# A change to a kernel

A Trainium2 kernel in raw Bass. Each change is traced through the code before it is run; then its result is given, and at the end why.

## The inputs

From the reference program:

~~~python
D_MODEL = 1024
BATCH = 1
SEQ = 512
DEPTH = 1
DEC_BATCH = 8
DEC_SEQ = 1
PAST_LEN = 4096
PAGE_SIZE = 128
MIX_WIDTH = D_MODEL
LRU_WIDTH = MIX_WIDTH // 2
LRU_HEADS = 8
LRU_HEAD_DIM = LRU_WIDTH // LRU_HEADS
CONV_WIDTH = 4
LRU_C = 8.0
MLA_WIDTH = MIX_WIDTH - LRU_WIDTH
MLA_HEADS = 8
QK_NOPE_DIM = 64
QK_ROPE_DIM = 32
QK_HEAD_DIM = QK_NOPE_DIM + QK_ROPE_DIM
V_HEAD_DIM = MLA_WIDTH // MLA_HEADS
Q_LORA_RANK = 256
KV_LORA_RANK = 128
ROPE_THETA = 10000.0
ATTN_SCALE = QK_HEAD_DIM ** -0.5
D_FF = 2816
FFN_CONV_WIDTH = 3
Q_BLOCK = 128
EPS = 1e-6
IN_COLS = 2 * LRU_WIDTH + Q_LORA_RANK + KV_LORA_RANK + QK_ROPE_DIM
IN_SPLITS = (LRU_WIDTH, 2 * LRU_WIDTH, 2 * LRU_WIDTH + Q_LORA_RANK,
             2 * LRU_WIDTH + Q_LORA_RANK + KV_LORA_RANK)
kernel_name = 'hymba_rglru_mla_convffn_adaln_step'
~~~

The reference program's inputs, by name, type and shape:

~~~text
x_prompt: float32 [1, 512, 1024]
x_sample: float32 [8, 1, 1024]
cache_kv_latent: float32 [1, 320, 128, 128]
cache_k_rope: float32 [1, 320, 128, 32]
state_lru_h: float32 [1, 8, 512]
state_lru_conv: float32 [1, 8, 3, 512]
state_ffn_conv: float32 [1, 8, 2, 5632]
page_table: int32 [8, 32]
c_prompt: float32 [1, 1024]
c_sample: float32 [8, 1024]
w_ada: float32 [1, 1024, 6144]
b_ada: float32 [1, 6144]
norm1_g: float32 [1, 1024]
w_in: float32 [1, 1024, 1440]
lru_conv_w: float32 [1, 4, 512]
lru_conv_b: float32 [1, 512]
lru_w_a: float32 [1, 8, 64, 64]
lru_b_a: float32 [1, 512]
lru_w_x: float32 [1, 8, 64, 64]
lru_b_x: float32 [1, 512]
lru_lambda: float32 [1, 512]
q_lora_norm_g: float32 [1, 256]
w_uq: float32 [1, 256, 768]
q_nope_norm_g: float32 [1, 64]
q_rope_norm_g: float32 [1, 32]
kv_lora_norm_g: float32 [1, 128]
k_rope_norm_g: float32 [1, 32]
w_ukv: float32 [1, 128, 1024]
k_nope_norm_g: float32 [1, 64]
lru_out_norm_g: float32 [1, 512]
mla_out_norm_g: float32 [1, 512]
w_o: float32 [1, 1024, 1024]
norm2_g: float32 [1, 1024]
w_up: float32 [1, 1024, 5632]
ffn_conv_w: float32 [1, 3, 5632]
ffn_conv_b: float32 [1, 5632]
w_down: float32 [1, 2816, 1024]
~~~

## The kernel

This version passes the check below. Parts that the changes do not touch are left out, as marked.

~~~python
import math
from contextlib import ExitStack
import concourse.bass as bass
from concourse import mybir
F32 = mybir.dt.float32
FR = mybir.dt.float32r
I32 = mybir.dt.int32
ALU = mybir.AluOpType
ACT = mybir.ActivationFunctionType
AX = mybir.AxisListType
RMAX = bass.bass_isa.ReduceOp.max
P = 128
D = 1024
KT = D // P
NP, NS = 512, 8
T = NP + NS
H = T // 2
LT = 4
LW = LT * P
HEADS = 8
NOPE, ROPE, VD = 64, 32, 64
QK = NOPE + ROPE
KV = 128
QL = 256
IN = 2 * LW + QL + KV + ROPE
# ... lines 26 to 37 left out
for _name, _n in (("b_ada", 48), ("norm1_g", 8), ("lru_conv_w", 16), ("lru_conv_b", 4), ("lru_b_a", 4), ("lru_b_x", 4),
                  ("lru_lambda", 4), ("q_lora_norm_g", 2), ("kv_lora_norm_g", 1), ("lru_out_norm_g", 4),
# ... lines 40 to 45 left out
for _name, _n in (("ident", P), ("ones", P), ("blk", P), ("perm", QK), ("mask", P), ("spread", P), ("cos", T),
                  ("sin", T), ("tail", 1), ("quarter", 1), ("pick", HEADS), ("cosq", 5 * ROPE // 2), ("sinq", 5 * ROPE // 2)):
# ... lines 48 to 50 left out
def constants():
# ... lines 52 to 57 left out
    blk[NOPE:, NOPE:] = 1.0 / ROPE
    c[:QK, CC["blk"]:CC["blk"] + QK] = blk
    half = ROPE // 2
# ... lines 61 to 65 left out
    for j in range(4):
        for d in range(ROPE):
            c[NOPE + d, CC["spread"] + ROPE * j + d] = 1.0
    inv = (np.float32(10000.0) ** (-np.arange(0, ROPE, 2, dtype=np.float32) / np.float32(ROPE))).astype(np.float32)
    pos = np.concatenate([np.arange(NP), np.full(NS, PAGES * PAGE)]).astype(np.float32)
# ... lines 71 to 77 left out
    for a in range(5):
        turn = ang[:, P * a:P * a + P] if a < 4 else np.repeat(ang[:, NP:NP + 1], P, axis=1)
# ... lines 80 to 98 left out
class Steps:
    def __init__(self, eng, sem):
        self.eng, self.sem, self.n, self.base = eng, sem, 0, 0
    def did(self, ins):
        ins.then_inc(self.sem, 1)
        self.n += 1
        return self.base + self.n
    def need(self, v):
        self.eng.wait_ge(self.sem, v)
    def seq(self, ins):
        self.need(self.did(ins))
# ... lines 110 to 115 left out
J_XT = [2, 3, 4, 6, 7, 8, 10, 11]
J_ROW = [1, 15]
J_N1, J_STATE, J_PAR, J_FPAR = 5, 9, 12, 14
J_COL = [13, 16]
HIGH_BY_ACT = (1, 3, 5)
# ... lines 121 to 128 stand in the diff
        slot = 3 if name[0] == "r" else n % 3
# ... lines 130 to 138 stand in the diff
    return n % 4 + 4 * (USED[n % 4] + n // 4)
J_GATE = [J_IN[f"g{n}"] for n in range(8)]
J_WIN = {m: J_IN[f"w{n}"] for n, m in enumerate(WIN_ORDER)}
J_ROW += [J_IN[f"r{n}"] for n in range(2, 6)]
J_COL += [J_IN[f"c{n}"] for n in range(2, 6)]
J_NQ, J_NKV, J_QS, J_GR, J_WT, J_QST, J_QA, J_SPREAD, J_NLRU = [J_IN[name] for name in ("nq", "nkv", "qs", "gr", "wt", "qst", "qa", "spread", "nlru")]
J_KR = [J_IN["kr0"], J_IN["kr1"]]
J_LOUT = [J_IN[f"l{n}"] for n in range(7)]
# ... lines 147 to 154 left out
def unit_jobs():
# ... lines 156 to 160 left out
    return {x: n for n, x in enumerate(order)}
# ... lines 162 to 192 left out
def build(nc, t):
    with ExitStack() as ctx:
        def sb(name, shape, dt=F32):
            return ctx.enter_context(nc.sbuf_tensor(name, shape, dt))
        def parts_at(name, shape, at):
            size = 4 * math.prod(shape[1:])
            return [nc.alloc_sbuf_tensor_at(f"{name}_{part}", shape, FR, offset=at + n * size) for n, part in enumerate(("high", "low"))]
# ... lines 200 to 207 left out
        hT = sb("hT", [P, KT, T])
        sq = sb("sq", [P, KT, T])
        rs = sb("rs", [P, T])
# ... lines 211 to 223 left out
        RB = sb("RB", [P, RB_SIZE])
# ... lines 225 to 229 left out
        def pr(name, k=0, n=1, rows=(0, P)):
            return par[rows[0]:rows[1], ROWS[name] + k:ROWS[name] + k + n]
# ... lines 232 to 234 left out
        st_tok = RB[0:24, 7 * D:7 * D + LW]
        h0_tok = RB[0:NS, 7 * D + LW:8 * D]
# ... lines 237 to 242 left out
        XX = RB[:, 0:2092].rearrange("p (t n) -> p t n", t=LT)
        XC, TI, AA, TA, GG = [RB[:, n:n + LT * T].rearrange("p (t n) -> p t n", t=LT) for n in (2092, 4172, 6252, 9040, 11120)]
# ... lines 245 to 247 left out
        h04 = h0T[:, :].rearrange("p (t b) -> p t b", t=LT)
# ... lines 249 to 256 left out
        otok = sb("otok", [P, 5, 160])
        lout = sb("lout", [16, 2, LW])
# ... lines 259 to 261 left out
        OLR = sb("OLR", [P, NS, KV])
# ... lines 263 to 265 left out
        new_all = sb("newrow", [P, NS * (KV + ROPE)])
# ... lines 267 to 288 left out
        vtok = XX[:, :, 0:HEADS * VD]
# ... lines 290 to 295 left out
        lru_sq = hT[:, LT:KT, :]
# ... lines 297 to 300 left out
        gdiag, gq8 = d8_all[NOPE:QK, 0:ROPE], d8_all[0:NOPE, :].rearrange("p (h n) -> p h n", h=HEADS)
# ... lines 302 to 342 left out
        ps = [ctx.enter_context(nc.psum_tensor(f"ps{i}", [P, 2, 512], F32)) for i in range(4)]
        psum_full = [sem(f"psum_full{i}") for i in range(4)]
        psum_free = [sem(f"psum_free{i}") for i in range(4)]
        def halves(j, rows=(0, P)):
            return ps[j % 4][rows[0]:rows[1], :, 0:H]
        def flat(j):
            return ps[j % 4][:, :, :].rearrange("p a b -> p (a b)")
# ... lines 350 to 369 left out
        s_sq = sem("squares_done")
        s_rs = sem("rstd_done")
# ... lines 372 to 379 left out
        s_lrud = sem("lru_dve_done")
        s_sp = sem("softplus_done")
        s_g = sem("gelu_done")
        s_kr = sem("k_rope_done")
        s_ql = sem("q_latent_normed")
        s_kvn = sem("kv_latent_normed")
        s_mix = sem("mixed_done")
# ... lines 387 to 464 left out
        def full(eng, j, lap=0):
            eng.wait_ge(psum_full[j % 4], j // 4 + 1 + lap)
# ... lines 467 to 498 left out
        def _(sp):
# ... lines 500 to 505 left out
            def modulation(c, slot, done):
                n, q = c // 4, c % 4
                sp.dma_start(ring[:, slot, :, :], wa[:, 2 * q:2 * q + 2, D * n:D * n + D]).then_inc(done, 16)
# ... lines 509 to 511 left out
            wi = t["w_in"].rearrange("l (k p) n -> p (l k) n", p=P)
            def w_in(n):
                m = WIN_ORDER[n]
                at, w = (0, P) if m < 11 else (NOPE, ROPE)
                if n >= 3:
                    sp.wait_ge(s_wilo, n - 2)
                sp.dma_start(RA[:, n % 3, :, at:at + w], wi[:, :, P * m:P * m + w]).then_inc(s_win[n % 3], 16)
            def x_half(h):
                sp.dma_start(x_tok[:, :, D // 2 * h:D // 2 * h + D // 2], x3[:, :, D // 2 * h:D // 2 * h + D // 2]).then_inc(s_x[h], 16)
            for c in range(8):
# ... lines 522 to 527 left out
                if c == 5:
                    w_in(0)
                    w_in(1)
# ... lines 531 to 533 left out
            w_in(2)
# ... lines 535 to 537 left out
            for g, name in enumerate(("lru_w_a", "lru_w_x")):
# ... lines 539 to 545 left out
            for n, chunks in ((3, ()), (4, (2, 3)), (5, (4,)), (6, (5,)), (7, (6, 7)), (8, (8,)), (9, (9,)), (10, (10, 11)),
                              (11, (12,))):
                w_in(n)
# ... lines 549 to 557 left out
            for a in range(5):
                sp.wait_ge(psum_free[(J_LOUT[a]) % 4], free_value(J_LOUT[a]))
            sp.dma_start(t["o_kv_p"].rearrange("l b (a p) d -> p (l b a) d", p=P), otok[:, 0:4, 0:KV]).then_inc(s_out, 16)
            sp.dma_start(t["o_kr_p"].rearrange("l b (a p) d -> p (l b a) d", p=P), otok[:, 0:4, KV:KV + ROPE]).then_inc(s_out, 16)
            sp.dma_start(t["o_kv_s"].rearrange("l b s d -> (l b s) d"), otok[0:NS, 4, 0:KV]).then_inc(s_out, 16)
            sp.dma_start(t["o_kr_s"].rearrange("l b s d -> (l b s) d"), otok[0:NS, 4, KV:KV + ROPE]).then_inc(s_out, 16)
            for a in range(5, 7):
                sp.wait_ge(psum_free[(J_LOUT[a]) % 4], free_value(J_LOUT[a]))
            sp.dma_start(t["o_lru_h_p"].rearrange("l b w -> (l b) w"), lout[0:1, 0, :]).then_inc(s_out, 16)
            sp.dma_start(t["o_lru_h_s"].rearrange("l b w -> (l b) w"), lout[1:9, 0, :]).then_inc(s_out, 16)
            sp.dma_start(t["o_lru_conv_p"].rearrange("l b r w -> (l b r) w"), lout[0:3, 1, :]).then_inc(s_out, 16)
            sp.dma_start(t["o_lru_conv_s"][0, :, 2, :], lout[3:11, 1, :]).then_inc(s_out, 16)
            full(sp, J_COL[5])
            sp.dma_start(newrow[0:1, :, :], otok[0:NS, 4, :]).then_inc(s_new, 16)
# ... lines 572 to 618 left out
        def _(pool):
            nc.gpsimd.memset(BD[:, :, :, :], 0.0).then_inc(s_bdz, 1)
            def add_squares(first, n, squares, added):
                for k in range(1, n):
                    pool.wait_ge(s_sq, squares + k + 1)
                    if k > 1:
                        pool.wait_ge(s_nsum, added + k - 1)
                    nc.gpsimd.tensor_tensor(sq[:, first, :], sq[:, first, :], sq[:, first + k, :], ALU.add).then_inc(s_nsum, 1)
# ... lines 627 to 636 left out
            def fetch(dst, src, rows, done):
                nc.gpsimd.indirect_dma_start(dst.rearrange("p c d -> p (c d)"), None, src, bass.IndirectOffsetOnAxis(ap=rows, axis=0)).then_inc(done, 16)
# ... lines 639 to 654 left out
            def new_key(e, s):
                nc.gpsimd.tensor_copy(kr_[e][0:1, PAGES, :], newrow[0:1, s, KV:KV + ROPE]).then_inc(s_newc, 1)
            def new_latent(e, s):
                nc.gpsimd.tensor_copy(lat[e][0:1, PAGES, :], newrow[0:1, s, 0:KV]).then_inc(s_newc, 1)
            for n in range(2):
                new_key(n, n)
                new_latent(n, n)
            def low_latents(u, g):
                j = key_job(u, "t", g)
                pool.wait_ge(s_tT, NG * u + g + 1)
# ... lines 665 to 670 stand in the diff
                for g in range(NG):
                    if 0 < u < NS - 1 and g == 1:
                        kfull(pool, key_job(u - 1, "t", NG - 1))
                        cached_keys((u + 1) % 2, u + 1)
                        new_key((u + 1) % 2, u + 1)
# ... lines 676 to 684 left out
            pool.wait_ge(s_rs, 7)
            for k in range(KT // 2, KT):
                nc.gpsimd.tensor_tensor(h2[:, k, 0:NP], xT[:, k, 0:NP], rs[:, 0:NP], ALU.mult).then_inc(s_hq, 1)
            with pool.Fori(0, FT // 2) as i:
                for e in range(2):
                    for g in range(2):
                        pool.wait_ge(psum_free[(up_job(2 * e + g)) % 4], free_value(up_job(2 * e + g), i))
                        nc.gpsimd.tensor_copy(UT[:, bass.ds(FT * g + 2 * i + e, 1), :], UU[e][:, g, NP:UW]).then_inc(s_ut, 1)
        @block.tensor
        def _(pe):
# ... lines 695 to 697 left out
            def both(j, lhsT, src, start, stop, rows=(0, P), lap=0):
                for h in range(2):
                    last = mm(ps[j % 4][rows[0]:rows[1], h, 0:H], lhsT, src[:, h * H:(h + 1) * H], start=start, stop=stop)
                return last
            def keep_busy(scratch, n):
                for _ in range(n):
                    mm(scratch, ones, cst[:, 0:2 * P], start=True, stop=True)
            spare = ps[3][:, 1, 0:2 * P]
# ... lines 706 to 710 left out
            def turn_x(k):
# ... lines 712 to 717 left out
                tr(flat(j)[:, NP:T], xs_tok[:, P * k:P * k + P], NS).then_inc(psum_full[j % 4], 1)
# ... lines 719 to 729 left out
            def later_chunk(c):
                mod_chunk(2 + c // 4, c % 4, (s_ada2[c % 2], 16 * (c // 2 + 1)))
# ... lines 732 to 738 left out
            def norm_sum(j, n, base, first=0):
                claim(pe, j)
                for k in range(n):
                    pe.wait_ge(s_sq, base + k + 1)
                    last = both(j, ones, sq[:, first + k, :], k == 0, k == n - 1)
# ... lines 744 to 779 left out
            keep_busy(spare, 5)
            mod_columns(1)
            keep_busy(spare, 4)
            def three(j, wH, wL, m, srcH, srcL, k, first, final):
                for n, (w, src) in enumerate(((wH, srcH), (wH, srcL), (wL, srcH))):
                    last = both(j, w[:, m, :], src[:, k, :], first and n == 0, final and n == 2)
                return last
            def w_in(n):
                m = WIN_ORDER[n]
                j = J_WIN[m]
                claim(pe, j)
                pe.wait_ge(s_wilo, n + 1)
                for k in range(KT):
                    if n == 0:
                        pe.wait_ge(s_hlo, k + 1)
                    last = three(j, wiH[:, n % 2, :, :], wiL[:, n % 2, :, :], k, hH, h1L, k, k == 0, k == KT - 1)
                last.then_inc(psum_full[j % 4], 1)
            for n, chunks in ((0, (0, 1)), (1, (2,)), (2, (3,)), (3, (4, 5)), (4, (6,))):
                w_in(n)
                for c in chunks:
                    later_chunk(c)
            mod_columns(2)
            w_in(5)
            later_chunk(7)
# ... lines 804 to 813 left out
            mm(flat(J_GR)[:, 0:ROPE], ones[NOPE:QK, :], gdiag, start=True, stop=True).then_inc(psum_full[J_GR % 4], 1)
# ... lines 815 to 819 left out
            w_in(6)
            later_chunk(8)
            later_chunk(9)
            norm_sum(J_NQ, 2, KT)
            w_in(7)
            later_chunk(10)
            mod_columns(3)
            norm_sum(J_NKV, 1, KT + 2, 2)
            w_in(8)
            later_chunk(11)
# ... lines 830 to 833 left out
            pe.wait_ge(s_sq, KT + 4)
            both(j, C("blk", QK, R)[:, NOPE:QK], sq[NOPE:QK, 3, :], True, True, R).then_inc(psum_full[j % 4], 1)
            w_in(9)
            later_chunk(12)
            later_chunk(13)
# ... lines 839 to 846 left out
            def keys_and_values(a):
                j = J_KV[a]
                claim(pe, j)
                mm(flat(j)[:, 0:512], kvT[:, P * a:P * a + P], wkn[:, :], start=True, stop=True)
                mm(flat(j)[:, 512:1024], kvT[:, P * a:P * a + P], wv, start=True, stop=True).then_inc(psum_full[j % 4], 1)
# ... lines 852 to 854 left out
            for k in range(2):
                for g in range(4):
                    last = mm(flat(J_QS)[32 * g:32 * g + 32, 0:2 * QK], qlT[:, k, NP:NP + 32], WQ[:, k, 2 * QK * g:2 * QK * g + 2 * QK],
                              start=(k == 0), stop=(k == 1))
            last.then_inc(psum_full[J_QS % 4], 1)
            j = J_KR[1]
            claim(pe, j)
# ... lines 862 to 905 stand in the diff
            for h in range(HEADS):
                last = mm(flat(J_QA)[:, NS * h:NS * h + NS], keyT[0:NOPE, P * h:P * h + P], gq8[:, h, :], start=True, stop=True)
# ... lines 908 to 913 stand in the diff
                pe.wait_ge(s_sq, KT + 4 + k + 1)
                last = both(j, ones, lru_sq[:, k, :], k == 0, k == LT - 1)
            last.then_inc(psum_full[j % 4], 1)
            def kclaim(j):
                if j < 3:
# ... lines 919 to 980 left out
            def pv(u):
# ... lines 982 to 984 left out
                mm(bank("pv")[:, KV:KV + HEADS], ones, pd[e], start=True, stop=True)
                for n in range(KTILES):
                    r = GROUP * (n % 4)
                    last = mm(bank("pv")[r:r + GROUP, 0:KV], snd_all[e][:, HEADS * n:HEADS * n + GROUP], lat[e][:, n, :], start=(n < 4), stop=(n >= KTILES - 4))
# ... lines 989 to 1003 left out
            def unit(u):
# ... lines 1005 to 1007 left out
                for g in range(NG):
# ... lines 1009 to 1014 left out
                    for n in range(GT[g]):
# ... lines 1016 to 1021 left out
                        for i, (a, b) in enumerate(products):
# ... lines 1023 to 1049 left out
            keep_busy(kflat(2)[:, 0:2 * P], 6)
# ... lines 1051 to 1057 left out
            keep_busy(ps[0][:, 0, 0:2 * P], 8)
            turn_max(NS)
            spread_max(NS)
            keep_busy(ps[0][:, 0, 0:2 * P], 3)
# ... lines 1062 to 1068 left out
            def out_projection(m, ks):
# ... lines 1070 to 1073 left out
                for k in ks:
                    if m == 0:
                        pe.wait_ge(s_mlo, k + 1)
                    for n, (w, src) in enumerate(((woH, mixed_high), (woH, mixed_low), (woL, mixed_high))):
# ... lines 1078 to 1097 left out
            pe.wait_ge(s_sq, 2 * KT + 12)
# ... lines 1099 to 1101 left out
            keep_busy(flat(j)[:, 768:1024], 4)
# ... lines 1103 to 1107 left out
            keep_busy(flat(up_job(0))[:, 0:2 * P], 8)
# ... lines 1109 to 1119 left out
            for m in range(KT):
                j = J_DOWN[m]
                claim(pe, j)
                for k in range(FT):
                    for n, (a, b) in enumerate(PIECES):
# ... lines 1125 to 1148 left out
        def _(act):
# ... lines 1150 to 1152 left out
            def rstd(j, width, rows=(0, P), lap=0, dst=None):
                full(act, j, lap)
                dst = rs[rows[0]:rows[1], :] if dst is None else dst
# ... lines 1156 to 1165 left out
            for k in range(KT):
                j = J_XT[k]
                act.wait_ge(psum_free[j % 4], free_value(j))
                A(sq[:, k, :], xT[:, k, :], ACT.Square).then_inc(s_sq, 1)
# ... lines 1170 to 1174 left out
            rstd(J_N1, D).then_inc(s_rs, 1)
# ... lines 1176 to 1178 left out
            for k in range(KT):
                act.wait_ge(s_hp, k + 1)
                A(h1[:, k, 0:NP], h1[:, k, 0:NP], ACT.Identity, bias=modT[:, k, 0:1], scale=gmod[:, k, 0:1]).then_inc(s_h, 1)
# ... lines 1182 to 1189 left out
            def latent(m, dst):
# ... lines 1191 to 1195 left out
                A(sq[rows[0]:rows[1], m - 8, :], dst, ACT.Square).then_inc(s_sq, 1)
# ... lines 1197 to 1200 left out
            for g, dst in ((0, TA), (1, TI)):
# ... lines 1202 to 1211 left out
            for k in range(LT):
                v = st.did(A(AA[:, k, :], TA[:, k, :], ACT.Exp, bias=small[:, 32 + k:33 + k], scale=small[:, 32 + k:33 + k]))
            st.need(v)
            for k in range(LT):
                A(TA[:, k, :], TA[:, k, :], ACT.Tanh, bias=small[:, 28 + k:29 + k], scale=small[:, 28 + k:29 + k]).then_inc(s_ta, 1)
# ... lines 1217 to 1219 left out
            rstd(J_NQ, QL, dst=sq[:, 0, :]).then_inc(s_rs, 1)
            latent(11, krT[NOPE:QK, :])
            in_high(9)
            rstd(J_NKV, KV, dst=sq[:, 1, :]).then_inc(s_rs, 1)
            act.wait_ge(s_tiny, 1)
            st.did(A(sq[:, 4:8, :], TA[:, :, :], ACT.Ln, bias=1.0))
            st.seq(A(TA[:, :, :], TA[:, :, :], ACT.Ln))
            act.sem_inc(s_lru, 1)
            def gate_branch(k):
                j = J_WIN[LT + k]
                full(act, j)
                A(two(GG[:, k, :]), halves(j), ACT.Copy).then_inc(psum_free[j % 4], 1)
            gate_branch(0)
            in_high(10)
            rstd(J_KR[0], 1, (NOPE, QK), dst=sq[NOPE:QK, 2, :]).then_inc(s_rs, 1)
            act.wait_ge(s_tiny, 2)
            A(TA[:, :, :], TA[:, :, :], ACT.Exp, scale=0.5).then_inc(s_lru, 1)
            gate_branch(1)
            in_high(11)
            def prep_squares(j, dst, w):
                full(act, j)
                A(dst[:, 0:w], flat(j)[:, 0:w], ACT.Square).then_inc(s_psq, 1)
            def prep_rstd(i, w):
                r = rr[(i + 1) % 2][:, 0:w]
                act.wait_ge(s_prd, i + 1)
                st.seq(A(r, r, ACT.Ln, bias=epsc, scale=1.0 / NOPE))
                A(r, r, ACT.Exp, scale=-0.5).then_inc(s_prs, 1)
            prep_squares(J_QS, qs_sq, 2 * QK)
            prep_rstd(0, 4)
            prep_squares(J_Q[0], query_sq, HEADS * QK)
            prep_rstd(1, 2 * HEADS)
            prep_squares(J_Q[1], query_sq, HEADS * QK)
            prep_rstd(2, 2 * HEADS)
            gate_branch(2)
            prep_squares(J_Q[2], query_sq, HEADS * QK)
            prep_rstd(3, 2 * HEADS)
            prep_squares(J_Q[3], query_sq, HEADS * QK)
            prep_rstd(4, 2 * HEADS)
# ... lines 1258 to 1281 stand in the diff
                A(ssd[e], ssd[e], ACT.Ln, bias=epsc, scale=1.0 / NOPE).then_inc(s_act2, 1)
                act.wait_ge(s_act2, u)
                A(ssd[e], ssd[e], ACT.Exp, scale=-0.5).then_inc(s_drs, 1)
            def probs(u):
                e = (u - 1) % 2
# ... lines 1287 to 1309 left out
            def mixed(u):
                r = VD * (u % 2)
                bfull(act, "mix", u)
                out = hT[r:r + VD, LT + u // 2, 0:NP].rearrange("p (n q) -> p n q", n=4)
# ... lines 1314 to 1316 left out
            def unit(u):
                for g in range(NG):
# ... lines 1319 to 1322 left out
                    for n in range(GT[g]):
# ... lines 1324 to 1328 left out
                        A(sqd[c % 3].rearrange("p (h n) -> p h n", h=2), kslot(j)[:, :, 0:4 * NOPE], ACT.Square).then_inc(s_sqd, 1)
# ... lines 1330 to 1350 left out
            full(act, J_LOUT[6])
# ... lines 1352 to 1363 left out
            act.wait_ge(s_mix, LT)
            for k in range(LT):
                A(mixed_high[k], hT[:, k, :], ACT.Copy).then_inc(s_mhi, 1)
# ... lines 1367 to 1370 left out
            for k in range(LT):
                A(sq[:, k, :], hT[:, LT + k, :], ACT.Square).then_inc(s_sq, 1)
            act.wait_ge(s_mix, LT)
            rstd(J_NMLA, LW).then_inc(s_rs, 1)
            for k in range(LT, KT):
                act.wait_ge(s_mix, k + 1)
                A(mixed_high[k], hT[:, k, :], ACT.Copy).then_inc(s_mhi, 1)
# ... lines 1378 to 1382 left out
            for k in range(KT):
# ... lines 1384 to 1386 left out
                A(sq[:, k, :], xT[:, k, :], ACT.Square).then_inc(s_sq, 1)
# ... lines 1388 to 1391 left out
            act.wait_ge(s_mix, 2 * LT)
            rstd(J_N2, D).then_inc(s_rs, 1)
            for k in range(KT):
# ... lines 1395 to 1398 left out
                A(h2[:, k, 0:NP], h2[:, k, 0:NP], ACT.Identity, bias=modT[:, 3 * KT + k, 0:1], scale=gmod[:, k, 0:1]).then_inc(s_h, 1)
# ... lines 1400 to 1447 left out
        def _(dve):
            V = nc.vector
            st = Steps(dve, s_dve)
            MUL, ADD, SUB = ALU.mult, ALU.add, ALU.subtract
            def copy_out(j, dst, src, ready=None):
                full(dve, j)
                V.tensor_copy(dst, src).then_inc(psum_free[j % 4], 1)
# ... lines 1455 to 1458 left out
            def mod_columns(n):
# ... lines 1460 to 1462 left out
                for b in range(2):
                    ins = V.tensor_tensor(modT[:, m + b:m + 8:2, :], turned[:, b, :, 0:9],
                                          pr("b_ada", m, 8)[:, b:8:2].unsqueeze(2).to_broadcast([P, 4, 9]), ADD)
                    st.did(ins) if b == 0 else ins.then_inc(psum_free[j % 4], 1)
                st.need(st.n)
            st.did(V.memset(small[:, 0:1], EPS))
            st.did(V.memset(small[:, 1:2], 0.0))
            st.did(V.memset(qscale, 1.0))
            st.did(V.memset(qlT[:, :, T:T + 24], 0.0))
# ... lines 1472 to 1474 left out
            V.scalar_tensor_tensor(cT[:, :, 0:9], gmod[:, :, :], 1.0, cT[:, :, 0:9], ADD, MUL).then_inc(psum_free[J_C % 4], 1)
            def add_square(k):
                dve.wait_ge(s_sq, k + 1)
                if k > 1:
                    dve.wait_ge(s_n1, k - 1)
                V.tensor_tensor(sq[:, 0, :], sq[:, 0, :], sq[:, k, :], ADD).then_inc(s_n1, 1)
# ... lines 1481 to 1491 left out
            st.did(V.tensor_copy(stT[:, :], flat(J_STATE)[:, 0:96]))
            V.tensor_copy(h0T[:, :], flat(J_STATE)[:, 96:128]).then_inc(psum_free[J_STATE % 4], 1)
            mod_columns(0)
            dve.wait_ge(s_rs, 1)
            for k in range(KT):
                V.tensor_tensor(h1[:, k, 0:NP], xT[:, k, 0:NP], rs[:, 0:NP], MUL).then_inc(s_hp, 1)
# ... lines 1498 to 1500 left out
            dec = h1[:, :, NP:T]
            v = st.did(V.tensor_tensor(dec, xT[:, :, NP:T], rs[:, NP:T].unsqueeze(1).to_broadcast([P, KT, NS]), MUL))
            mod_rows(1)
            mod_columns(1)
            st.need(v)
            for n in range(2):
                dve.wait_ge(psum_free[J_COL[n] % 4], free_value(J_COL[n]))
            V.scalar_tensor_tensor(gmod[:, :, :], modT[:, KT:2 * KT, :], 1.0,
                                   pr("norm1_g", 0, KT).unsqueeze(2).to_broadcast([P, KT, 9]), ADD, MUL).then_inc(s_gain, 1)
            dve.wait_ge(s_gain, 1)
            st.seq(V.tensor_tensor(dec, dec, gmod[:, :, 1:9], MUL))
            V.tensor_tensor(dec, dec, modT[:, 0:KT, 1:9], ADD).then_inc(s_dec, 1)
# ... lines 1513 to 1522 left out
            lam = pr("lru_lambda", 0, 4)
# ... lines 1524 to 1527 left out
            st.seq(V.tensor_scalar(acc, u, 2.0, None, ADD))
# ... lines 1529 to 1531 left out
            st.seq(V.tensor_scalar(acc, z2, 2.0 / 17, 2.0 / 15, MUL, ADD))
            for n in range(6, -1, -1):
                st.seq(V.tensor_tensor(acc, acc, z2, MUL))
                st.seq(V.tensor_scalar(acc, acc, 2.0 / (2 * n + 1), None, ADD))
            st.seq(V.tensor_tensor(acc, acc, z, MUL))
            st.seq(V.tensor_scalar(small[:, 36:40], small[:, 36:40], 0.0, None, ALU.max))
            st.seq(V.tensor_tensor(acc, acc, small[:, 36:40], ADD))
            st.did(V.tensor_scalar(small[:, 28:32], acc, 4.0, None, MUL))
            st.did(V.tensor_scalar(small[:, 32:36], acc, -4.0, None, MUL))
            v = st.did(V.tensor_scalar(small[:, 20:24], pr("lru_b_a", 0, 4), 0.5, None, MUL))
            st.need(v)
            V.tensor_scalar(small[:, 24:28], pr("lru_b_x", 0, 4), 0.5, None, MUL).then_inc(s_sp, 1)
            full(dve, J_WIN[0])
            pads = st.did(V.memset(XX[:, :, 0:3], 0.0))
            for k in range(LT):
                j = J_WIN[k]
                full(dve, j)
                V.tensor_copy(two(XX[:, k, 3:3 + T]), halves(j)).then_inc(psum_free[j % 4], 1)
                dve.wait_ge(psum_free[j % 4], free_value(j))
                if k == 0:
                    st.need(pads)
                for tap in range(4):
                    w = pr("lru_conv_w", 4 * tap + k)
                    x = XX[:, k, tap:tap + NP]
                    if tap == 0:
                        st.seq(V.tensor_scalar(XC[:, k, 0:NP], x, w, pr("lru_conv_b", k), MUL, ADD))
                    else:
                        st.seq(V.scalar_tensor_tensor(XC[:, k, 0:NP], x, w, XC[:, k, 0:NP], MUL, ADD))
                if k == 2:
                    mod_rows(2)
            dec, tmp = XC[:, :, NP:T], AA[:, :, 0:NS]
            for tap in range(4):
                w = pr("lru_conv_w", 4 * tap, 4).unsqueeze(2).to_broadcast([P, LT, NS])
                x = st4[:, :, :, tap] if tap < 3 else XX[:, :, 3 + NP:3 + T]
                st.seq(V.tensor_tensor(tmp, x, w, MUL))
                other = pr("lru_conv_b", 0, 4).unsqueeze(2).to_broadcast([P, LT, NS]) if tap == 0 else dec
                ins = V.tensor_tensor(dec, tmp, other, ADD)
# ... lines 1569 to 1574 left out
            st.did(V.tensor_tensor(qscale[0:NOPE, :], pr("gq", 0, 1, (0, NOPE)), pr("gk", 0, 1, (0, NOPE)), MUL))
            V.tensor_scalar(gdiag, C("ident", QK, (NOPE, QK))[:, NOPE:QK], pr("gq", 0, 1, (NOPE, QK)), None, MUL).then_inc(s_gdiag, 1)
            dve.wait_ge(s_cst, 16)
            dve.wait_ge(s_pt, 16)
            V.tensor_scalar(row_of[:, :], page_of[:, :], 4.0, C("quarter", 1), MUL, ADD).then_inc(s_row, 1)
            dve.wait_ge(s_row, 1)
            for n in range(2):
                V.tensor_scalar(half_of[:, n, :], row_of[:, :], 2.0, float(n), MUL, ADD).then_inc(s_row, 1)
            full(dve, J_GR)
            first, second = [flat(J_GR)[:, n:n + ROPE // 2].unsqueeze(1).to_broadcast([P, 5, ROPE // 2]) for n in (0, ROPE // 2)]
            cosq, sinq = [C(x, 5 * ROPE // 2).rearrange("p (a n) -> p a n", a=5) for x in ("cosq", "sinq")]
            st.did(V.tensor_tensor(CG[:, :, 0:ROPE // 2], cosq, first, MUL))
            st.did(V.tensor_tensor(CG[:, :, ROPE // 2:ROPE], cosq, second, MUL))
            st.did(V.scalar_tensor_tensor(SG[:, :, 0:ROPE // 2], sinq, -1.0, second, MUL, MUL))
            V.tensor_tensor(SG[:, :, ROPE // 2:ROPE], sinq, first, MUL).then_inc(psum_free[J_GR % 4], 1)
# ... lines 1590 to 1593 left out
            V.scalar_tensor_tensor(TI[:, :, :], TI[:, :, :], 1.0, XC[:, :, :], ADD, MUL).then_inc(s_xcd, 1)
            dve.wait_ge(s_ta, 4)
            V.tensor_scalar(TA[:, :, :], TA[:, :, :], 1e-18, None, ALU.max).then_inc(s_tiny, 1)
            dve.wait_ge(s_rs, 2)
            for k in range(2):
                V.scalar_tensor_tensor(qlT[:, k, 0:T], qlT[:, k, 0:T], pr("q_lora_norm_g", k), sq[:, 0, :], MUL, MUL).then_inc(s_ql, 1)
            mod_columns(3)
            dve.wait_ge(s_rs, 3)
            V.scalar_tensor_tensor(kvT[:, :], kvT[:, :], pr("kv_lora_norm_g"), sq[:, 1, :], MUL, MUL).then_inc(s_kvn, 1)
            dve.wait_ge(s_lru, 1)
            V.scalar_tensor_tensor(TA[:, :, :], TA[:, :, :], LN2, sq[:, 4:8, :], ADD, SUB).then_inc(s_tiny, 1)
            mod_rows(4)
            dve.wait_ge(s_rs, 4)
            R = (NOPE, QK)
            kr = krT[NOPE:QK, :]
            V.scalar_tensor_tensor(kr, kr, pr("gk", 0, 1, R), sq[NOPE:QK, 2, :], MUL, MUL).then_inc(s_kr, 1)
# ... lines 1610 to 1621 stand in the diff
                x = x[:, 0:heads * QK].rearrange("p (h d) -> p h d", d=QK)
                st.did(V.tensor_reduce(r[:, 0:heads], x[:, :, 0:NOPE], AX.X, ADD))
                st.seq(V.tensor_reduce(r[:, heads:2 * heads], x[:, :, NOPE:QK], AX.X, ADD))
                V.tensor_scalar(r[:, heads:2 * heads], r[:, heads:2 * heads], 2.0, None, MUL).then_inc(s_prd, 1)
            def prep_queries(i, j, dst, heads, a, done):
                r = rr[(i + 1) % 2]
                dve.wait_ge(s_prs, i + 1)
                src = flat(j)[:, 0:heads * QK].rearrange("p (h d) -> p h d", d=QK)
                dst = dst.rearrange("p (h d) -> p h d", d=QK)
                x = dst[:, :, NOPE:QK]
                V.tensor_tensor(x, src[:, :, NOPE:QK], r[:, heads:2 * heads].unsqueeze(2).to_broadcast([P, heads, ROPE]), MUL)
                st.did(V.tensor_tensor(dst[:, :, 0:NOPE], src[:, :, 0:NOPE], r[:, 0:heads].unsqueeze(2).to_broadcast([P, heads, NOPE]), MUL))
                st.need(st.n)
                dve.sem_inc(psum_free[j % 4], 1)
                ta, tb = [y[:, 0:heads * ROPE].rearrange("p (h d) -> p h d", d=ROPE) for y in ropes]
                h = ROPE // 2
                def table(y, n0, n1):
                    return y[:, a, n0:n1].unsqueeze(1).to_broadcast([P, heads, n1 - n0])
                st.did(V.tensor_tensor(ta, x, table(CG, 0, ROPE), MUL))
                st.did(V.tensor_tensor(tb[:, :, 0:h], x[:, :, h:ROPE], table(SG, 0, h), MUL))
                st.seq(V.tensor_tensor(tb[:, :, h:ROPE], x[:, :, 0:h], table(SG, h, ROPE), MUL))
                V.tensor_tensor(x, ta, tb, ADD).then_inc(done, 1)
# ... lines 1644 to 1646 left out
            dve.wait_ge(s_kr, 1)
            j = J_KR[1]
            full(dve, j)
            V.tensor_tensor(two(qrot[NOPE:QK, :]), halves(j, R), two(C("sin", T, R)), MUL).then_inc(psum_free[j % 4], 1)
            st.seq(V.tensor_tensor(kr, kr, C("cos", T, R), MUL))
            dve.wait_ge(psum_free[j % 4], free_value(j))
            V.tensor_tensor(kr, kr, qrot[NOPE:QK, :], ADD).then_inc(s_kr, 1)
            prep_queries(0, J_QS, qs, 2, 4, s_qs)
# ... lines 1655 to 1660 stand in the diff
                V.tensor_copy(kwH[:, e, :, 0:4 * NOPE], wk2).then_inc(s_kw, 1)
            dve.wait_ge(s_kw, 2)
            for e in range(2):
                V.tensor_tensor(kwL[:, e, :, 0:4 * NOPE], wk2, kwH[:, e, :, 0:4 * NOPE].bitcast(F32), SUB).then_inc(s_kw, 1)
            mod_columns(4)
# ... lines 1666 to 1668 left out
            dve.wait_ge(s_kr, 2)
            dve.wait_ge(s_qtok, 4)
            V.tensor_copy(headk[NOPE:QK, :], krT[NOPE:QK, 0:NP]).then_inc(s_krk, 1)
            def key_sums(a):
                dve.wait_ge(s_psq, 6 + a)
                V.tensor_reduce(rr[a % 2][:, 0:HEADS], key_sq[a % 2].rearrange("p (h d) -> p h d", d=NOPE), AX.X, ADD).then_inc(s_prd, 1)
            def prep_keys(a):
                j = J_KV[a]
                dve.wait_ge(s_prs, 6 + a)
                dve.wait_ge(s_vtok, a + 1)
                V.tensor_tensor(ktok[:, a, :].rearrange("p (h d) -> p h d", d=NOPE), flat(j)[:, 0:512].rearrange("p (h d) -> p h d", d=NOPE),
# ... lines 1680 to 1690 stand in the diff
                src = flat(J_QST)[0:QK, P * i:P * i + P].rearrange("p (g n) -> p g n", g=4)[:, :, 0:NS]
                V.tensor_scalar(gq8[:, i:HEADS:2, :], src[0:NOPE], qscale[0:NOPE, :], None, MUL).then_inc(s_qg, 1)
# ... lines 1693 to 1714 stand in the diff
            dve.wait_ge(s_bdz, 2)
            src = flat(J_SPREAD)[:, 0:NS * HEADS].rearrange("p (b h) -> p b h", b=NS)
            for n in range(4):
                rows = slice(ROPE * n, ROPE * n + ROPE)
                ins = V.tensor_copy(QBD[rows, :, n, :], src[rows, :, :])
                st.did(ins) if n < 3 else ins.then_inc(psum_free[J_SPREAD % 4], 1)
# ... lines 1721 to 1729 stand in the diff
                e = (u - 1) % 2
                dve.wait_ge(s_drs, u)
                kfree(dve, key_job(u - 1, "k", KTILES - 1))
                V.tensor_tensor(snd[e], snd[e], ssd[e], MUL).then_inc(s_sm, 1)
                dve.wait_ge(s_sm, 3 * u - 2)
                V.tensor_tensor(snd[e], snd[e], srd[e], ADD).then_inc(s_sm, 1)
                dve.wait_ge(s_sm, 3 * u - 1)
                last = snd[e][:, HEADS * PAGES:HEADS * KTILES]
                V.tensor_scalar(last, last, C("tail", 1), None, ADD).then_inc(s_sm, 1)
# ... lines 1739 to 1749 left out
            def prob_sums(u):
                e = (u - 1) % 2
                dve.wait_ge(s_dp, u)
                V.tensor_reduce(pd[e], snd[e].rearrange("p (c h) -> p h c", h=HEADS), AX.X, ADD).then_inc(s_pd, 1)
            def finish(u):
                bfull(dve, "pv", u)
                st.did(V.reciprocal(DEN[:, u - 1, :], bank("pv")[:, KV:KV + HEADS]))
                V.tensor_copy(OLR[:, u - 1, :], bank("pv")[:, 0:KV]).then_inc(is_free("pv"), 1)
# ... lines 1758 to 1763 left out
            def row_max(u, name, blocks):
                bfull(dve, name, u)
                at = 0
                for n in blocks:
                    w, c = P * (n + 1), PPOS[n]
                    d = bank(name)[:, at + P * n:at + w]
                    V.tensor_tensor(d, d, C("mask"), ADD).then_inc(s_msk, 1)
# ... lines 1771 to 1780 left out
            def turned_probs(u, name, blocks):
                bfull(dve, name, u)
                at = 0
                for n in blocks:
                    w = P * (n + 1)
                    ins = V.tensor_copy(hpt[:, 0:n + 1, P * n:P * n + P], bank(name)[:, at:at + w].rearrange("p (a n) -> p a n", n=P))
                    st.did(ins) if n != blocks[-1] else ins.then_inc(is_free(name), 1)
                    at += w
            def unit(u):
                for g in range(NG):
                    for n in range(GT[g]):
# ... lines 1792 to 1795 left out
                        V.tensor_reduce(ssd[e][:, HEADS * c:HEADS * c + HEADS], sqd[c % 3].rearrange("p (m d) -> p m d", d=NOPE),
                                        AX.X, ADD).then_inc(s_sqr, 1)
# ... lines 1798 to 1822 left out
                            turned_probs(u, "p3", (3,))
                        if (g, n) == (6, 3):
                            turned_probs(u, "p1", (1,))
                        if (g, n) == (6, 3) and u < NS - 1:
                            split_queries(u + 1)
# ... lines 1828 to 1833 stand in the diff
            head_max(NS)
            shift(NS)
            prob_sums(NS)
            def low_part(k):
                dve.wait_ge(s_mhi, k + 1)
                V.tensor_tensor(mixed_low[k], hT[:, k, :], mixed_high[k].bitcast(F32), SUB).then_inc(s_mlo, 1)
# ... lines 1840 to 1853 left out
            V.tensor_copy(hT[:, LT:KT, NP:T], flat(J_VP)[:, 0:LT * NS].rearrange("p (k n) -> p k n", n=NS)).then_inc(psum_free[J_VP % 4], 1)
            dve.wait_ge(s_rs, 6)
            for k in range(LT + 1):
                if k < LT:
                    V.scalar_tensor_tensor(hT[:, LT + k, :], hT[:, LT + k, :], pr("mla_out_norm_g", k), rs[:, :], MUL, MUL).then_inc(s_mix, 1)
                if k > 0:
                    low_part(LT + k - 1)
            def residual(j, m, gate, done, nth):
                g = modT[:, gate + m, 0:1]
                full(dve, j)
                b0, b1 = ps[j % 4][:, 0, 0:H], ps[j % 4][:, 1, 0:NP - H]
                V.tensor_tensor(d8[:, m, :], ps[j % 4][:, 1, NP - H:H], modT[:, gate + m, 1:9], MUL).then_inc(s_d8, 1)
                v = st.did(V.scalar_tensor_tensor(xT[:, m, 0:H], b0, g, xT[:, m, 0:H], MUL, ADD))
                V.scalar_tensor_tensor(xT[:, m, H:NP], b1, g, xT[:, m, H:NP], MUL, ADD).then_inc(psum_free[j % 4], 1)
                dve.wait_ge(s_d8, nth)
                st.need(v)
                dve.wait_ge(psum_free[j % 4], free_value(j))
                V.tensor_tensor(xT[:, m, NP:T], xT[:, m, NP:T], d8[:, m, :], ADD).then_inc(done, 1)
# ... lines 1872 to 1882 left out
            st.seq(V.tensor_scalar(gmod[:, :, :], modT[:, 4 * KT:5 * KT, :], 1.0, None, ADD))
            st.seq(V.tensor_tensor(gmod[:, :, :], gmod[:, :, :], pr("norm2_g", 0, KT).unsqueeze(2).to_broadcast([P, KT, 9]), MUL))
            dve.wait_ge(s_rs, 7)
            dec = h2[:, :, NP:T]
            for k in range(KT // 2):
                V.tensor_tensor(h2[:, k, 0:NP], xT[:, k, 0:NP], rs[:, 0:NP], MUL).then_inc(s_hp, 1)
                if k > 0:
                    st.need(st.n)
                if k == 0:
                    st.did(V.tensor_tensor(dec, xT[:, :, NP:T], rs[:, NP:T].unsqueeze(1).to_broadcast([P, KT, NS]), MUL))
                elif k == 1:
                    st.did(V.tensor_tensor(dec, dec, gmod[:, :, 1:9], MUL))
                elif k == 2:
                    st.seq(V.tensor_tensor(dec, dec, modT[:, 3 * KT:4 * KT, 1:9], ADD))
# ... lines 1897 to 1903 left out
            def down_low(m):
                for n, (a, b) in enumerate(PIECES):
# ... lines 1906 to 1908 left out
            def mlp(i, e, left):
# ... lines 1910 to 1914 left out
                for g in range(2):
# ... lines 1916 to 1920 left out
                    st.did(V.tensor_scalar(cv[:, 0:NP], u[:, 0:NP], w[0], w[3], MUL, ADD))
                    st.seq(V.tensor_scalar(cv[:, NP:T], fs[:, :, 0], w[0], w[3], MUL, ADD))
                    st.did(V.scalar_tensor_tensor(cv[:, 0:NP], u[:, 1:1 + NP], w[1], cv[:, 0:NP], MUL, ADD))
                    st.seq(V.scalar_tensor_tensor(cv[:, NP:T], fs[:, :, 1], w[1], cv[:, NP:T], MUL, ADD))
                    st.seq(V.scalar_tensor_tensor(cv[:, :], u[:, 2:2 + T], w[2], cv[:, :], MUL, ADD))
# ... lines 1926 to 1954 left out
_INS = ["x_prompt", "x_sample", "cache_kv_latent", "cache_k_rope", "state_lru_h", "state_lru_conv", "state_ffn_conv",
        "page_table", "c_prompt", "c_sample", "w_ada", "b_ada", "norm1_g", "w_in", "lru_conv_w", "lru_conv_b", "lru_w_a",
        "lru_b_a", "lru_w_x", "lru_b_x", "lru_lambda", "q_lora_norm_g", "w_uq", "q_nope_norm_g", "q_rope_norm_g",
        "kv_lora_norm_g", "k_rope_norm_g", "w_ukv", "k_nope_norm_g", "lru_out_norm_g", "mla_out_norm_g", "w_o", "norm2_g",
        "w_up", "ffn_conv_w", "ffn_conv_b", "w_down"]
_OUTS = [("o_y_p", (1, NP, D)), ("o_y_s", (NS, 1, D)), ("o_kv_p", (1, 1, NP, KV)), ("o_kr_p", (1, 1, NP, ROPE)),
         ("o_lru_h_p", (1, 1, LW)), ("o_lru_conv_p", (1, 1, 3, LW)), ("o_ffn_conv_p", (1, 1, 2, 2 * FF)),
         ("o_kv_s", (1, NS, 1, KV)), ("o_kr_s", (1, NS, 1, ROPE)), ("o_lru_h_s", (1, NS, LW)),
         ("o_lru_conv_s", (1, NS, 3, LW)), ("o_ffn_conv_s", (1, NS, 2, 2 * FF))]
# ... lines 1964 to 1981 left out
~~~

## The check

Each version is built for the chip and then run in the instruction-level simulator with its race detector on. The run must end, and the outputs must be finite and agree with the reference within bounds. A version can fail by a data race, a semaphore race, a deadlock, NaN or inf, wrong values, a read of memory that it has not written, or a refusal by the build. The simulator fills memory that was never written with NaN and refuses most reads of bytes that still belong to an earlier tile.

## Change 1, to the kernel above

~~~diff
--- before.py
+++ after.py
@@ -121,8 +121,9 @@
 WIN_ORDER = [0, 1, 2, 3, 8, 9, 10, 11, 4, 5, 6, 7]
 IN_ORDER = (["w0", "r2", "w1", "w2", "w3", "r3", "w4", "c2", "w5"] + [f"g{n}" for n in range(8)]
             + ["gr", "wt", "w6", "r4", "nq", "w7", "c3", "nkv", "w8", "kr0", "w9", "r5", "qs", "kr1", "q0", "q1", "w10", "c4",
-               "q2", "q3", "kv0", "kv1", "w11"])
-PREP_ORDER = ["c5", "qst", "kv2", "kv3"] + [f"l{n}" for n in range(7)] + ["qa", "spread", "nlru"]
+               "q2", "q3", "w11", "kv0", "kv1"])
+PREP_ORDER = [("c5", 1), ("qst", 3), ("l0", 1), ("l1", 3), ("l2", 1), ("l3", 3), ("kv2", 2), ("kv3", 0), ("qa", 1), ("spread", 3),
+              ("l4", 1), ("l5", 3), ("l6", 2), ("nlru", 0)]
 def number_jobs():
     used, jobs, n = [J_COL[1] // 4 + 1, 4, 4, 4], {}, 1
     for name in IN_ORDER:
@@ -130,9 +131,9 @@
         n += name[0] != "r"
         jobs[name] = slot + 4 * used[slot]
         used[slot] += 1
-    for n, name in enumerate(PREP_ORDER):
-        jobs[name] = n % 4 + 4 * used[n % 4]
-        used[n % 4] += 1
+    for name, slot in PREP_ORDER:
+        jobs[name] = slot + 4 * used[slot]
+        used[slot] += 1
     return jobs, used
 J_IN, USED = number_jobs()
 def job(n):
@@ -665,6 +666,7 @@
                 kfree(pool, j)
                 c = 4 * P - GT[g] * P
                 nc.gpsimd.tensor_tensor(latL[:, g % 3, c:4 * P], turned[:, g % 3, c:4 * P], latH[:, g % 3, c:4 * P].bitcast(F32), ALU.subtract).then_inc(s_lo, 1)
+            pool.wait_ge(s_mix, LT)
             for g in range(2):
                 low_latents(0, g)
             for u in range(NS):
@@ -862,44 +864,44 @@
             pe.wait_ge(s_kr, 1)
             both(j, C("perm", QK, R)[:, NOPE:QK], krT[NOPE:QK, :], True, True, R).then_inc(psum_full[j % 4], 1)
             queries(0)
-            keep_busy(spare, 6)
+            keep_busy(spare, 3)
             queries(1)
             w_in(10)
             later_chunk(14)
             mod_columns(4)
             queries(2)
             queries(3)
+            w_in(11)
+            later_chunk(15)
             pe.wait_ge(s_kvn, 1)
             keys_and_values(0)
             keys_and_values(1)
-            keep_busy(spare, 3)
-            w_in(11)
-            later_chunk(15)
             mod_columns(5)
             claim(pe, J_QST)
             pe.wait_ge(s_qs, 1)
             for i in range(2):
                 last = tr(flat(J_QST)[0:QK, P * i:P * i + P], qs[:, QK * i:QK * i + QK], P)
             last.then_inc(psum_full[J_QST % 4], 1)
-            keys_and_values(2)
-            keys_and_values(3)
-            pe.wait_ge(s_kr, 2)
-            for a in range(5):
+            def stored_rows(a):
                 j = J_LOUT[a]
                 n = P if a < 4 else NS
-                if a in (2, 3):
-                    keep_busy(flat(J_LOUT[a - 1])[:, 512:768], 3)
                 claim(pe, j)
                 tr(flat(j)[0:n, 0:KV], kvT[:, P * a:P * a + n], P)
                 mm(flat(j)[0:n, KV:KV + ROPE], krT[NOPE:QK, P * a:P * a + n], C("ident", QK, R)[:, NOPE:QK],
                    start=True, stop=True).then_inc(psum_full[j % 4], 1)
-            pe.wait_ge(s_lrud, 1)
-            for n, (src, c0, w) in enumerate(((TA, NP - 1, 9), (XX, NP, 11))):
+            def stored_columns(n, src, c0, w):
                 j = J_LOUT[5 + n]
                 claim(pe, j)
                 for k in range(LT):
                     last = tr(flat(j)[0:w, P * k:P * k + P], src[:, k, c0:c0 + w], P)
                 last.then_inc(psum_full[j % 4], 1)
+            pe.wait_ge(s_kr, 2)
+            stored_rows(0)
+            stored_rows(1)
+            stored_rows(2)
+            stored_rows(3)
+            keys_and_values(2)
+            keys_and_values(3)
             claim(pe, J_QA)
             pe.wait_ge(s_qg, 4)
             pe.wait_ge(psum_free[J_WT % 4], free_value(J_WT))
@@ -908,6 +910,10 @@
             last.then_inc(psum_full[J_QA % 4], 1)
             claim(pe, J_SPREAD)
             mm(flat(J_SPREAD)[:, 0:NS * HEADS], C("spread", P, R), QRS[NOPE:QK, :, :], start=True, stop=True).then_inc(psum_full[J_SPREAD % 4], 1)
+            stored_rows(4)
+            pe.wait_ge(s_lrud, 1)
+            stored_columns(0, TA, NP - 1, 9)
+            stored_columns(1, XX, NP, 11)
             j = J_NLRU
             claim(pe, j)
             for k in range(LT):
@@ -1258,24 +1264,26 @@
             def key_squares(a):
                 prep_squares(J_KV[a], key_sq[a % 2], 512)
                 A(vtok[:, a, :], flat(J_KV[a])[:, 512:1024], ACT.Copy).then_inc(s_vtok, 1)
-            key_squares(0)
-            key_squares(1)
-            prep_rstd(5, HEADS)
-            prep_rstd(6, HEADS)
+            def lru_squares(first):
+                for k in range(first, first + 2):
+                    A(lru_sq[:, k, :], GG[:, k, :], ACT.Square).then_inc(s_sq, 1)
             gate_branch(3)
             for k in range(LT):
                 act.wait_ge(psum_free[J_WIN[LT + k] % 4], free_value(J_WIN[LT + k]))
             A(GG[:, :, :], GG[:, :, :], ACT.Gelu_apprx_tanh).then_inc(s_g, 1)
             nc.scalar.preload_act_table_set("natural_log_exp_and_others")
+            key_squares(0)
+            key_squares(1)
+            prep_rstd(5, HEADS)
+            act.wait_ge(s_lrud, 2)
+            lru_squares(0)
+            prep_rstd(6, HEADS)
+            lru_squares(2)
             key_squares(2)
             key_squares(3)
             prep_rstd(7, HEADS)
-            act.wait_ge(s_lrud, 2)
-            for k in range(LT):
-                A(lru_sq[:, k, :], GG[:, k, :], ACT.Square).then_inc(s_sq, 1)
             prep_rstd(8, HEADS)
             rstd(J_NLRU, LW).then_inc(s_rs, 1)
-            act.wait_ge(s_mix, LT)
             def rstd_keys(u):
                 e = (u - 1) % 2
                 act.wait_ge(s_sqr, KTILES * u)
@@ -1610,12 +1618,10 @@
             dve.wait_ge(s_lru, 2)
             st.seq(V.memset(TA[:, :, 0:1], 1.0))
             st.seq(V.scalar_tensor_tensor(TI[:, :, :], TI[:, :, :], 0.5, TA[:, :, :], MUL, MUL))
-            for k in range(LT):
-                v = st.did(V.tensor_tensor_scan(TA[:, k, 0:NP], AA[:, k, 0:NP], TI[:, k, 0:NP], 0.0, MUL, ADD))
-            v = st.did(V.tensor_tensor(TA[:, :, NP:T], AA[:, :, NP:T], h04, MUL))
-            st.need(v)
-            V.tensor_tensor(TA[:, :, NP:T], TA[:, :, NP:T], TI[:, :, NP:T], ADD).then_inc(s_lrud, 1)
-            dve.wait_ge(s_lrud, 1)
+            def scan(k):
+                return st.did(V.tensor_tensor_scan(TA[:, k, 0:NP], AA[:, k, 0:NP], TI[:, k, 0:NP], 0.0, MUL, ADD))
+            scan(0)
+            scan(1)
             def prep_sums(i, x, heads):
                 r = rr[(i + 1) % 2]
                 dve.wait_ge(s_psq, i + 1)
@@ -1655,6 +1661,12 @@
             for a in range(2):
                 prep_sums(1 + a, query_sq, HEADS)
                 prep_query_tile(a)
+            scan(2)
+            scan(3)
+            v = st.did(V.tensor_tensor(TA[:, :, NP:T], AA[:, :, NP:T], h04, MUL))
+            st.need(v)
+            V.tensor_tensor(TA[:, :, NP:T], TA[:, :, NP:T], TI[:, :, NP:T], ADD).then_inc(s_lrud, 1)
+            dve.wait_ge(s_lrud, 1)
             dve.wait_ge(s_wkn, 16)
             wk2 = wkn[:, :].rearrange("p (g n) -> p g n", g=2)
             for e in range(2):
@@ -1680,11 +1692,14 @@
                                 rr[a % 2][:, 0:HEADS].unsqueeze(2).to_broadcast([P, HEADS, NOPE]), MUL).then_inc(s_ktok, 1)
                 dve.wait_ge(s_ktok, a + 1)
                 dve.sem_inc(psum_free[j % 4], 1)
-            key_sums(0)
-            key_sums(1)
-            prep_keys(0)
-            prep_keys(1)
+            def stored_rows(a):
+                j = J_LOUT[a]
+                n = P if a < 4 else NS
+                full(dve, j)
+                V.tensor_copy(otok[0:n, a, :], flat(j)[0:n, 0:KV + ROPE]).then_inc(psum_free[j % 4], 1)
             mod_rows(5)
+            dve.wait_ge(s_g, 1)
+            V.tensor_tensor(GG[:, :, :], TA[:, :, :], GG[:, :, :], MUL).then_inc(s_lrud, 1)
             mod_columns(5)
             full(dve, J_QST)
             for i in range(2):
@@ -1693,22 +1708,18 @@
                 V.tensor_copy(QRS[NOPE:QK, :, i:HEADS:2], src[NOPE:QK].rearrange("p g n -> p n g")).then_inc(s_qg, 1)
             dve.wait_ge(s_qg, 4)
             dve.sem_inc(psum_free[J_QST % 4], 1)
-            dve.wait_ge(s_g, 1)
-            V.tensor_tensor(GG[:, :, :], TA[:, :, :], GG[:, :, :], MUL).then_inc(s_lrud, 1)
+            key_sums(0)
+            stored_rows(0)
+            stored_rows(1)
+            key_sums(1)
+            prep_keys(0)
+            prep_keys(1)
+            stored_rows(2)
+            stored_rows(3)
             key_sums(2)
             key_sums(3)
             prep_keys(2)
-            for a in range(5):
-                j = J_LOUT[a]
-                n = P if a < 4 else NS
-                full(dve, j)
-                V.tensor_copy(otok[0:n, a, :], flat(j)[0:n, 0:KV + ROPE]).then_inc(psum_free[j % 4], 1)
-                if a == 0:
-                    prep_keys(3)
-            for n, w in enumerate((9, 11)):
-                j = J_LOUT[5 + n]
-                full(dve, j)
-                V.tensor_copy(lout[0:w, n, :], flat(j)[0:w, 0:LW]).then_inc(psum_free[j % 4], 1)
+            prep_keys(3)
             full(dve, J_QA)
             V.tensor_copy(QA[:, :, :].rearrange("p b h -> p h b"), flat(J_QA)[:, 0:NS * HEADS].rearrange("p (h b) -> p h b", h=HEADS)).then_inc(psum_free[J_QA % 4], 1)
             full(dve, J_SPREAD)
@@ -1721,9 +1732,14 @@
             st.need(st.n)
             dve.wait_ge(psum_free[J_SPREAD % 4], free_value(J_SPREAD))
             dve.sem_inc(s_qbd, 1)
-            dve.wait_ge(s_rs, 5)
-            for k in range(LT):
-                V.scalar_tensor_tensor(hT[:, k, :], GG[:, k, :], pr("lru_out_norm_g", k), rs[:, :], MUL, MUL).then_inc(s_mix, 1)
+            stored_rows(4)
+            for n, w in enumerate((9, 11)):
+                j = J_LOUT[5 + n]
+                full(dve, j)
+                V.tensor_copy(lout[0:w, n, :], flat(j)[0:w, 0:LW]).then_inc(psum_free[j % 4], 1)
+            def lru_normed():
+                for k in range(LT):
+                    V.scalar_tensor_tensor(hT[:, k, :], GG[:, k, :], pr("lru_out_norm_g", k), rs[:, :], MUL, MUL).then_inc(s_mix, 1)
             def by_key(x):
                 return x.rearrange("p (c h) -> p c h", h=HEADS)
             def scores_max(u):
@@ -1828,6 +1844,8 @@
             split_queries(0)
             for e in range(2):
                 V.memset(snd_all[e][:, KTILES * HEADS:], 0.0).then_inc(s_tailz, 1)
+            dve.wait_ge(s_rs, 5)
+            lru_normed()
             for u in range(NS):
                 unit(u)
             scores_max(NS)
~~~

### Trace

1. Hunks in order.
   - IN_ORDER: "w11" moves ahead of "kv0","kv1". PREP_ORDER: explicit slots replace the rotation.
   - number_jobs: uses the explicit slots, so USED changes.
   - Pool: new `pool.wait_ge(s_mix, LT)` before the first low_latents.
   - PE: w_in(11) and chunk 15 precede kv0; stored_rows 0-3 precede kv2 and kv3; stored_rows(4) and stored_columns follow SPREAD; fewer keep_busy.
   - ACT: gate_branch(3) and Gelu precede key_squares(0); lru_squares is split around prep_rstd(6); `act.wait_ge(s_mix, LT)` is removed.
   - DVE: scans 2 and 3 move after two query tiles; the GG product precedes mod_columns(5); key_sums, stored_rows and prep_keys are interleaved; the lout copies come later; lru_normed follows split_queries(0) and the snd_all memsets.

2. Slots in IN_ORDER. The non-r names count from n = 1: c4 is 1, q2 2, q3 0, w11 1, kv0 2, kv1 0. Prep: c5, l0, l2, qa, l4 on 1; qst, l1, l3, spread, l5 on 3; kv2, l6 on 2; kv3, nlru on 0. PE issues w11, kv0, kv1, c5, qst, l0, l1, l2, l3, kv2, kv3, qa, spread, l4, l5, l6, nlru. Per slot this is w11,c5,l0,l2,qa,l4 / kv0,kv2,l6 / kv1,kv3,nlru / qst,l1,l3,spread,l5, exactly the numbering. `job(n)` takes USED per slot, so unequal counts only shift its base.

3. Does any claim wait for a DVE step that itself waits behind it?
   - w11 needs c4 free, from DVE mod_columns(4), which precedes mod_rows(5). kv0 and kv1 need q2 and q3, whose tiles stand in DVE's lines before key_sums is defined, left out.
   - DVE mod_rows(5) needs chunk 15, which PE now issues before kv0. `dve.wait_ge(s_g, 1)` needs the Gelu, which needs w11 only. mod_columns(5) then meets c5.
   - l0 needs c5; l1 needs qst; both are released before DVE key_sums(0). l2 needs l0: DVE stored_rows(0) sits right after key_sums(0), which needs s_psq 6 (QS, Q0-Q3, kv0).
   - kv2 needs kv0, released by prep_keys(0); kv3 needs kv1, by prep_keys(1). These need s_prs 6 and 7.
   No cycle so far.

4. The ACT/DVE handshake. prep_rstd(5) waits s_prd 6, given by key_sums(0). ACT then waits s_lrud 2, given by the GG product earlier in DVE's stream. prep_rstd(6) waits s_prd 7, from key_sums(1), which needs s_psq 7 from key_squares(1), already issued. prep_keys(1) follows. Then key_squares(2) and (3) give s_psq 8 and 9, key_sums 2 and 3 give s_prd 8 and 9, and prep_rstd(7) and (8) give s_prs 8 and 9. The chain runs out cleanly.

5. Buffer reuse there. key_squares(2) overwrites key_sq[0]; prep_rstd(5) has waited for key_sums(0). key_squares(3) overwrites key_sq[1]; prep_rstd(6) has waited for key_sums(1). key_sums(2) overwrites rr[0] after prep_keys(0), whose `dve.wait_ge(s_ktok, a + 1)` shows completion; rr[1] likewise. prep_rstd(5+a) uses rr[(6+a)%2], equal to rr[a%2].

6. Tail of the prep on PE. qa needs l2 and spread needs l3, both copied by DVE before key_sums(2). l4 needs the QA copy, l5 the SPREAD release, l6 kv2 through prep_keys(2), nlru kv3 through prep_keys(3). DVE copies QA, SPREAD, l4, l5, l6 in that order. s_sq reaches 12 after the latents and 16 after lru_squares; nlru asks for KT+4+k+1 = 13..16. rstd(J_NLRU) gives s_rs 5, then lru_normed gives s_mix 4.

7. The new Pool wait: could DVE need Pool first? lru_normed waits only s_rs 5, and split_queries(0) and the memsets go before it. Nothing on the printed path to s_rs 5 uses low_latents.

8. Does the scan split lose an order? DVE runs scans 0-3 in order, and `st.need(v)` on the later multiply covers all four counts; s_lrud 1 follows with its wait, before the GG product. ACT and PE readers wait on s_lrud. DVE-written query scratch (`ropes`, query tokens) is now written before scans 2 and 3 read AA and TI; those views' definitions are left out, so overlap cannot be decided.

9. vtok is XX columns 0:512. stored_columns(1, XX, 512, 11) reads 512:523, so its later place does not meet key_squares' writes. stored_columns(0) reads TA; the GG product reads TA but writes GG. The lout copies stand before split_queries and the memsets on DVE, so those follow the TA reads.

10. lru_squares writes hT[:, 4:8] earlier, before key_squares(2) and key_squares(3) on ACT. Its GG source is covered by `act.wait_ge(s_lrud, 2)`. Whether wv or qs lies in that half of hT is in lines left out.

11. Removed ACT wait on s_mix: which ACT writes could now overtake lru_normed's reads of GG and rs? sqd comes from key products; if all three split terms need latL, then, since Pool's latL now waits for s_mix, these squares are ordered behind it. ACT's high copies for the first groups of unit 0 lack that chain; group 1 of unit 0 may precede s_mix. The place of latH is left out. rs is next rewritten by ACT far later, after the units.

12. snd_all memset and split_queries now precede the GG reads on the same engine. If either lay over GG the values would be wrong; the addresses are left out. No printed line shows an overlap.

13. SP: otok stores wait on free_value of l0..l4 and lout stores on l5, l6; these follow the renumbering. `full(sp, J_COL[5])` still follows w11 and chunk 15 on PE, and newrow leaves after l4. The nested stored_rows, scan and lru_normed bind their own names; operands and engines are those of the moved lines.

14. Weighing. Slot order, claims and the semaphore handshakes close on printed lines. The riskiest access is the early ACT work of unit 0 without its own s_mix wait, closed for sqd by `pool.wait_ge(s_mix, LT)`; the remaining risk is aliasing in unseen views. The forecast is a pass.

Verdict before the run: it passes the check (chance of passing: 67 in 100).

### Result

The version passed the check. It also gave the right result on a Trainium2 chip.

## Why change 1 passed

A near version deadlocked:

~~~text
DeadlockException: Deadlock detected!
simulate(): machine quiescent with 23 timeline(s) still parked — deadlock:
  core 0 I-163: parked on SemWait { wait: SyncWait { sync_type: semaphore, id: 106, ant_name: Some("psum_free2"), wait_mode: sem_ge_imm, wait_value: Some(17), wait_reg: None }, receive_overhead_ns: 0 }
  core 0 I-1748: parked on SemWait { wait: SyncWait { sync_type: semaphore, id: 104, ant_name: Some("psum_free0"), wait_mode: sem_ge_imm, wait_value: Some(17), wait_reg: None }, receive_overhead_ns: 12 }
[cut]
~~~

From that version to this one:

~~~diff
--- before.py
+++ after.py
@@ -123,5 +123,6 @@
             + ["gr", "wt", "w6", "r4", "nq", "w7", "c3", "nkv", "w8", "kr0", "w9", "r5", "qs", "kr1", "q0", "q1", "w10", "c4",
                "q2", "q3", "w11", "kv0", "kv1"])
-PREP_ORDER = ["c5", "qst", "l0", "l1", "kv2", "kv3", "l2", "l3", "l4", "l5", "qa", "spread", "l6", "nlru"]
+PREP_ORDER = [("c5", 1), ("qst", 3), ("l0", 1), ("l1", 3), ("l2", 1), ("l3", 3), ("kv2", 2), ("kv3", 0), ("qa", 1), ("spread", 3),
+              ("l4", 1), ("l5", 3), ("l6", 2), ("nlru", 0)]
 def number_jobs():
     used, jobs, n = [J_COL[1] // 4 + 1, 4, 4, 4], {}, 1
@@ -131,7 +132,7 @@
         jobs[name] = slot + 4 * used[slot]
         used[slot] += 1
-    for n, name in enumerate(PREP_ORDER):
-        jobs[name] = n % 4 + 4 * used[n % 4]
-        used[n % 4] += 1
+    for name, slot in PREP_ORDER:
+        jobs[name] = slot + 4 * used[slot]
+        used[slot] += 1
     return jobs, used
 J_IN, USED = number_jobs()
@@ -898,8 +899,8 @@
             stored_rows(0)
             stored_rows(1)
+            stored_rows(2)
+            stored_rows(3)
             keys_and_values(2)
             keys_and_values(3)
-            stored_rows(2)
-            stored_rows(3)
             claim(pe, J_QA)
             pe.wait_ge(s_qg, 4)
@@ -1720,9 +1721,4 @@
             prep_keys(2)
             prep_keys(3)
-            stored_rows(4)
-            for n, w in enumerate((9, 11)):
-                j = J_LOUT[5 + n]
-                full(dve, j)
-                V.tensor_copy(lout[0:w, n, :], flat(j)[0:w, 0:LW]).then_inc(psum_free[j % 4], 1)
             full(dve, J_QA)
             V.tensor_copy(QA[:, :, :].rearrange("p b h -> p h b"), flat(J_QA)[:, 0:NS * HEADS].rearrange("p (h b) -> p h b", h=HEADS)).then_inc(psum_free[J_QA % 4], 1)
@@ -1737,4 +1733,9 @@
             dve.wait_ge(psum_free[J_SPREAD % 4], free_value(J_SPREAD))
             dve.sem_inc(s_qbd, 1)
+            stored_rows(4)
+            for n, w in enumerate((9, 11)):
+                j = J_LOUT[5 + n]
+                full(dve, j)
+                V.tensor_copy(lout[0:w, n, :], flat(j)[0:w, 0:LW]).then_inc(psum_free[j % 4], 1)
             def lru_normed():
                 for k in range(LT):
~~~

The code's rule decides: a PSUM job may be claimed only after the previous job on its slot is released, and that release must not stand later in a queue that is waiting for the new job.

The easiest break is `mod_columns(5)`. PE issues c5 after kv0 and kv1. DVE takes c5 before `key_sums(0)` and `prep_keys(1)`, which lead to kv1's release.

The near version's `n % 4` put c5 on slot 0, directly behind kv1. PE then needed kv1 free, while DVE waited for c5 ahead of `prep_keys(1)`: a cycle.

The message fits. Slot 0 starts at 5 and gives twelve jobs to w2 through kv1, so kv1 has index 16, and `psum_free0` 17 is likely its release, awaited by c5's claim (I-1748). Slot 2 starts at 4; kv0 has index 15 and l0, then on slot 2, index 16, so `psum_free2` 17 is likely SP waiting for l0 (I-163). This takes `free_value` as index plus one; its lines are left out.

Here `("c5", 1)` places c5 behind w11. ACT releases w11 in `gate_branch(3)`, which stands before `key_squares(0)`. `PREP_ORDER` with `for name, slot in PREP_ORDER:` makes that choice explicit.

The trace in hindsight. The forecast was right. Steps 2 and 3 decided it through the slot lists and claims, though step 3's second point ends at "mod_columns(5) then meets c5" without naming the release that c5's claim waits for: w11's, by `gate_branch(3)`.
Step 3 is false in "the Gelu, which needs w11 only": the loop over `J_WIN[LT + k]` waits for w8, w9, w10 and w11.
Step 11's "all three split terms need latL" rests on left-out product lines and is too wide: only the last of the three terms reads latL, and the squares wait for all three. Steps 8, 10 and 12 left aliasing open; the passing run showed no race or wrong value from it, and the chip's result was right.

To carry over. When PSUM jobs are renumbered or reissued, take each job's predecessor on its slot and check that the predecessor's release does not stand behind a wait for the new job in the releasing engine's queue.
